# A change to a kernel

A Trainium2 kernel in raw Bass. Each change is traced through the code before it is run; then its result is given, and at the end why.

## The inputs

From the reference program:

~~~python
D_MODEL = 1024
BATCH = 1
SEQ = 256
DEPTH = 2
BLOCK = 128
EPS = 1e-6
NEG = -1e30
MLA_HEADS = 8
MLA_Q_RANK = 256
MLA_KV_RANK = 128
MLA_NOPE = 64
MLA_ROPE = 32
MLA_V = 64
MLA_WIDTH = MLA_HEADS * MLA_V
ROPE_THETA = 10000.0
SWA_HEADS = 8
SWA_KV_HEADS = 2
SWA_GROUP = SWA_HEADS // SWA_KV_HEADS
SWA_HEAD_DIM = 64
SWA_WINDOW = 128
SWA_WIDTH = SWA_HEADS * SWA_HEAD_DIM
SWA_KV_WIDTH = SWA_KV_HEADS * SWA_HEAD_DIM
DIFF_HEADS = 4
DIFF_HEAD_DIM = 64
DIFF_WIDTH = DIFF_HEADS * 2 * DIFF_HEAD_DIM
REL_BUCKETS = 32
REL_MAX_DIST = 128
REL_HEADS = SWA_HEADS + DIFF_HEADS
N_BRANCH = 3
IN_SPLITS = (MLA_Q_RANK, MLA_KV_RANK, MLA_ROPE, MLA_WIDTH,
             SWA_WIDTH, SWA_KV_WIDTH, SWA_KV_WIDTH, SWA_WIDTH,
             DIFF_WIDTH, DIFF_WIDTH, DIFF_WIDTH, DIFF_WIDTH,
             N_BRANCH * D_MODEL)
IN_COLS = sum(IN_SPLITS)
N_EVEN = (DEPTH + 1) // 2
N_ODD = DEPTH // 2
LRU_WIDTH = D_MODEL // 2
LRU_BLOCKS = 8
LRU_BLOCK = LRU_WIDTH // LRU_BLOCKS
TOP_K = 2
def setup_inputs(seed=0):
    out = dict(first_inputs(seed))
    for name, value in second_inputs(seed + 1).items():
        if name != "x":
            out[name + "_2"] = value
    return out
def setup_inputs(seed=0):
    import zlib
    import numpy as np
    out = dict(_drawn_inputs(seed))
    spreads = {}
    factors = {'g_q': 4.65,
     'sink': 8.0,
     'norm_mix_2': 2.936,
     'norm_ffn_2': 2.77,
     'norm_final_2': 8.11,
     'ev_ga_b_2': 8.0,
     'ev_gx_b_2': 8.0,
     'ev_f_b_2': 15.131,
     'od_gate_b_2': 5.156,
     'od_head_norm_2': 4.667}
    for name, (base, spread) in spreads.items():
        noise = np.random.default_rng([zlib.crc32(name.encode()), seed]).standard_normal(out[name].shape)
        drawn = base * np.exp(spread * noise) if base else spread * noise
        out[name] = __import__('jax').numpy.asarray(drawn.astype(out[name].dtype))
    for name, factor in factors.items():
        out[name] = (out[name] * factor).astype(out[name].dtype)
    return out
~~~

## The kernel

This version passes the check below. Parts that the changes do not touch are left out, as marked.

~~~python
from contextlib import ExitStack
import numpy as np
import concourse.bass as bass
from concourse import mybir
F32 = mybir.dt.float32
F32R = mybir.dt.float32r
I32 = mybir.dt.int32
U32 = mybir.dt.uint32
ALU = mybir.AluOpType
ACT = mybir.ActivationFunctionType
AX_X = mybir.AxisListType.X
P = 128
# ... lines 13 to 18 left out
def shape_constants(S):
# ... lines 20 to 44 left out
    before = (j < i)
    flip = np.eye(P)[::-1]
    iota = np.tile(np.arange(P)[None, :], (P, 1))
    out = dict(ident=np.eye(P), onehot=onehot, window=window, cos=cos, sin=sin, rot=rot, causal=causal,
               chunkmask=chunkmask, restart=restart, pick=pick, before=before,
               flip=flip, iota=iota)
# ... lines 51 to 53 left out
        self.known, self.counts = known, {}
    def tick(self, sem, *step, by=1):
        self.counts[sem.name] = self.counts.get(sem.name, 0) + by
        self.counts[(sem.name, *step)] = self.counts[sem.name]
        return by
    def when(self, sem, *step):
        return self.known.get((sem.name, *step), 1)
def two_blocks(nc, A, C, out, known):
    _, S, D = A["x"].shape
    L = A["w_in"].shape[0]
    KD, NT = D // P, S // P
    FF = A["ev_ffn_w1_2"].shape[2]
    NE, _, FE = A["od_exp_w1_2"].shape[1:]
    SLOT, RING = 2176, 6
    ticks = Ticks(known)
    tick, when = ticks.tick, ticks.when
# ... lines 70 to 80 left out
    def sem(name):
        return ctx.enter_context(nc.semaphore(name))
# ... lines 83 to 103 left out
    ident = sb("ident", P)
    mean = {n: sb(f"mean{n}", P) for n in (1024, 256, 128)}
    vecs = sb("vecs", 192)
# ... lines 107 to 113 left out
    sbias = sb("sbias", 2 * NT * S, within=dense)
    probsT = sb("probsT", 2, NT, S, within=dense)
    zeros_sb = split(sbias, 2 * NT * S)[:, 0:512]
    sbias = split(sbias, 2, NT, S)
    tmp = sb("tmp", 2, S, within=dense)
# ... lines 119 to 131 left out
    before, iota = mean[256], mean[128]
    flat = place(3 * KD * S)
    gates = split(flat, 24, S)
    table_up, lines = split(flat[:, 0:12 * 384], 12, 384), flat[:, 4608:5120]
    flip, onehot_sb, window_sb = flat[:, 5120:5248], flat[0:32, 5248:5760], None
    table = place(12, 384)
# ... lines 138 to 141 left out
    rowsA, rowsB = cq_flat[:, 0:P], cq_flat[:, P:2 * P]
# ... lines 143 to 145 left out
    qb, kb, vb = place(4, S), place(S), place(NT, P)
    xin = place(8 * S)
    qkc = split(xin, 8, S)
    xin = split(xin, NT, D)
    qc, kc = qkc[:, 0:4], qkc[:, 4:8]
# ... lines 151 to 154 left out
    ada_sum, ada_product = place(2, S), place(KD, S)
# ... lines 156 to 194 left out
    NA = rows[-1][3]
# ... lines 196 to 199 left out
    NB = rows[-1][3] - NA
    def vec(name, i, n=1):
        a = vec_at[name] + i
        return vecs[:, a:a + n]
# ... lines 204 to 208 left out
    c_act, c_t = few(8), few(8)
    modsum, mod, gain, gpost = few(24), few(24), few(8), few(8)
# ... lines 211 to 213 left out
    lamv, lamp, lame = split(few(4 * L), 4, L), few(2 * L), few(2 * L)
    nlam, gsub = few(L), few(L)
    mx, nmx, den, rden, esink, scl = (split(few(8), 4, 2) for _ in range(6))
    fb, eps = few(1), few(1)
# ... lines 218 to 223 left out
    item_expert, item_count = few(MAXI + 1), few(1)
    ssum = few(2)
# ... lines 226 to 232 stand in the diff
    psum_ready = sem("psum_ready")
    act_step, dve_step = sem("act_step"), sem("dve_step")
    x_ready, h_ready, sq_ready, rstd_ready = sem("x_ready"), sem("h_ready"), sem("sq_ready"), sem("rstd_ready")
    left_hi_ready, left_ready = sem("left_hi_ready"), sem("left_ready")
    piece_hi_ready, piece_ready = sem("piece_hi_ready"), sem("piece_ready")
    lame_ready, root_ready = sem("lame_ready"), sem("root_ready")
    vecs_ready, mod_ready, const_ready = sem("vecs_ready"), sem("mod_ready"), sem("const_ready")
    ada_ready, ada1_ready, ada1_step, modsum_ready, table_ready = \
        sem("ada_ready"), sem("ada1_ready"), sem("ada1_step"), sem("modsum_ready"), sem("table_ready")
# ... lines 242 to 258 left out
    stream = []
    where = {}
    loaded_at = []
    def item(key, src, shape=None, copies=None):
        n = len(stream)
        where[key] = n
        shape = shape or tuple(src.shape[1:])
        assert int(np.prod(shape)) <= SLOT
        at = (n % RING) * SLOT
        tile = split(ring[:, at:at + int(np.prod(shape))], *shape)
        copies = copies(tile) if copies else [(tile, src)]
        stream.append((tile, copies))
        loaded_at.append((loaded_at[n - RING] if n >= RING else 0) + 16 * len(copies))
# ... lines 272 to 283 stand in the diff
                 ("kvb", 1440, 1696), ("zb", 1696, 1952), ("zb1", 1952, 2208), ("qc", 2208, 2464),
                 ("qc1", 2464, 2720), ("kc", 2720, 2976), ("kc1", 2976, 3232), ("vc", 3232, 3488),
                 ("vc1", 3488, 3744), ("zc", 3744, 4000), ("zc1", 4000, 4256)]
        for key, a, b in edges:
# ... lines 288 to 300 left out
            if key == "za1":
# ... lines 302 to 304 left out
                    for k in range(2) for a_, b_, c_, d_ in ((0, 512, 0, HEAD), (512, 768, HEAD, HEAD + ROPE))])
                ukv = A["w_ukv"][l].rearrange("p (h d) -> p h d", d=2 * HEAD)
# ... lines 307 to 315 stand in the diff
                    item(("ada", l + 1, j), cols("w_ada", l + 1, 256 * j, 256 * j + 256))
            item(("gcols", l, i), cols("w_in", l, 4256 + 256 * i, 4512 + 256 * i))
# ... lines 318 to 324 left out
    for n, key in enumerate(EVEN_IN):
# ... lines 326 to 336 left out
    for n, key in enumerate(ODD_IN):
# ... lines 338 to 353 left out
        key, j = pieces[n]
# ... lines 355 to 358 left out
    written, freed_at = {}, {}
    def wrote(*key):
        tick(psum_ready, *key)
        return 1
    def psum(eng, *key):
        eng.wait_ge(psum_ready, when(psum_ready, *key))
        return bank[known.get(("bank", *key), 0)]
# ... lines 366 to 372 left out
    SCALE = {"a": float(HEAD + ROPE) ** -0.5, "b": HEAD ** -0.5, "c": HEAD ** -0.5, "f": HEAD ** -0.5}
# ... lines 374 to 391 left out
    def after(q):
# ... lines 393 to 405 left out
    scratch = nc.dram_tensor("scratch", (12, 512), F32, kind="Internal").ap()
    block = ctx.enter_context(nc.Block())
    @block.tensor
    def _(pe):
# ... lines 410 to 412 left out
        def claim(group, key, freed_by, *step):
            n = order[group][turn[group] % 4]
            turn[group] += 1
            if n in busy:
                pe.wait_ge(busy[n][0], busy[n][1])
            busy[n] = (freed_by, when(freed_by, *step))
            ticks.counts[("bank", *key)] = n
            return bank[n]
        def take(*key):
            n = where[key]
            pe.wait_ge(slot_loaded[n % RING], loaded_at[n])
            return stream[n][0]
        def release(*key):
            freed_at[where[key]] = (psum_ready, ticks.counts["psum_ready"])
        def chunk(key, group, freed_by, step, K, left, right, cols=S, rows=P, base=0, fresh=None):
# ... lines 428 to 434 left out
        def mean_square(key, n, scale, tile=sq, first=0):
            b = claim("gemm", ("ms", *key), rstd_ready, *key)
            for k in range(n):
                pe.wait_ge(sq_ready, when(sq_ready, *key, k))
                m = nc.tensor.matmul(b[:, 0:S], mean[scale], tile[:, first + k], start=(k == 0), stop=(k == n - 1))
            m.then_inc(psum_ready, wrote("ms", *key))
        def project(slot, key, n, freed_by, src=h, K=KD, first=0, fresh=None):
# ... lines 442 to 444 left out
        def project_tokens(slot, key, width, freed_by, src=h, K=KD, a=0):
# ... lines 446 to 450 left out
            m.then_inc(psum_ready, wrote(*key))
        def product(b, left, right, first, last):
# ... lines 453 to 461 left out
        def project_piece(item_key, j, key, freed_by, fresh=None):
# ... lines 463 to 468 left out
            m.then_inc(psum_ready, wrote(*key))
            release_piece(item_key, j)
        def project_tokens_pieces(item_key, key, freed_by):
# ... lines 472 to 476 left out
            for t in range(NT):
                for k in range(KD):
                    m = product(b[:, t * 256:t * 256 + 256],
                                [a[:, k, t * P:t * P + P] for a in (left_hi, left_lo)], [a[:, :, k] for a in w],
                                k == 0, k == KD - 1)
# ... lines 482 to 512 stand in the diff
            .then_inc(psum_ready, wrote("lines"))
        pe.wait_ge(consts_set, when(consts_set, "ones"))
        pe.wait_ge(const_ready, when(const_ready, "lamp"))
        b = claim("gemm", ("lams",), lame_ready, "lame")
        nc.tensor.matmul(b[:, 0:2 * L], ones_sb[0:HEAD, 0:P], lamp[0:HEAD, :], start=True, stop=True)\
            .then_inc(psum_ready, wrote("lams"))
        def scores(u):
# ... lines 520 to 527 left out
            elif br == "c":
                pe.wait_ge(proj_ready, when(proj_ready, "kc", l, i // 2))
            else:
                pe.wait_ge(proj_ready, when(proj_ready, "kf", 3))
                pe.wait_ge(clog_ready, when(clog_ready, "all"))
# ... lines 533 to 551 left out
        def turn_probs(u):
# ... lines 553 to 559 left out
            m.then_inc(psum_ready, wrote("t", br, l, i))
        def values(u):
# ... lines 562 to 579 left out
            m.then_inc(psum_ready, wrote("o", br, l, i))
        def run_units(us, between, ahead=0):
            for u in us[:ahead]:
                scores(u)
            for n in range(len(us) + 2):
# ... lines 585 to 589 left out
                    turn_probs(us[n - 1])
                if n > 1 and us[n - 2][3]:
# ... lines 592 to 598 stand in the diff
                    m = nc.tensor.matmul(b[:, 2 * a + j:2 * a + j + 1], sums[:, a, P * j:P * j + P], ones_sb[:, 0:1],
                                         start=True, stop=True)
# ... lines 601 to 618 stand in the diff
            w = take("ckv", l)
            project(w, ("ckv", l), 1, proj_ready)
            chunk(("kr", l), "gemm", proj_ready, ("kr", l), KD, lambda k: w[:, k, P:2 * P], lambda k: h[:, k])
            release("ckv", l)
            for j in range(2):
                key = "za" + "1" * j
                w = take(key, l)
                project(w, ("za", l), 2, z_ready, first=2 * j)
                release(key, l)
# ... lines 628 to 634 stand in the diff
                chunk(("qn", l, m_), "gemm", proj_ready, ("qn", l, m_), 2,
                      lambda k: w[:, k, P * m_:P * m_ + P], lambda k: cq[:, k])
# ... lines 637 to 648 left out
            for t in range(NT):
                b = claim("gemm", ("va", l, t), proj_ready, "va", l, t)
                nc.tensor.matmul(b, cq[:, 2, P * t:P * t + P], w[:, 1], start=True, stop=True)\
                    .then_inc(psum_ready, wrote("va", l, t))
            release("ukv", l)
            for i in range(2):
                key = "qb" + "1" * i
# ... lines 656 to 661 stand in the diff
            release("kvb", l)
            for name in ("zb", "qc", "kc", "vc", "zc"):
                for j in range(2):
                    w = take(name + "1" * j, l)
                    if name == "vc":
                        project_tokens(w, ("vc", l, j), 256, proj_ready)
# ... lines 668 to 674 stand in the diff
                    slot[0] = take("gcols", l, n // 2)
                chunk(("gcols", l, n), "gemm", tanh_ready, ("gcols", l, n), KD,
# ... lines 677 to 685 left out
            for i in range(4):
                b = claim("gemm", ("ms", "sub", l, i), rstd_ready, "sub", l, i)
                pe.wait_ge(sq_ready, when(sq_ready, "sub", l, i, 0))
                nc.tensor.matmul(b[:, 0:S], mean[128], subsq[:, i], start=True, stop=True)\
                    .then_inc(psum_ready, wrote("ms", "sub", l, i))
# ... lines 691 to 839 left out
        for name, src, ready in (("h", h, None), ("x", x, None)):
# ... lines 841 to 866 left out
        def scatter():
            for r, n in enumerate(SC):
                t, half = divmod(r, 2)
# ... lines 870 to 881 left out
        m.then_inc(item_products, tick(item_products, by=max(span(item_products), 1)))
# ... lines 883 to 946 left out
    def _(act):
        def fetch(s, dst, src, **how):
            act.dma_start(dst, src, **how).then_inc(s, tick(s, by=16))
        for dst, ap, n, end in rows:
# ... lines 951 to 956 stand in the diff
        for n, name in enumerate(("lam_q1", "lam_k1", "lam_q2", "lam_k2")):
            fetch(loaded_bias, lamv[0:HEAD, n], A[name].rearrange("l d -> d l"),
# ... lines 959 to 962 left out
        fetch(loaded_tables, iota8, C["iota"][:, 0:8])
        fetch(loaded_tables, flip, C["flip"])
# ... lines 965 to 988 stand in the diff
                nc.scalar.activation(sq[:, k], src[:, k], ACT.Square).then_inc(sq_ready, tick(sq_ready, *key, k))
                behind(k)
        def piece_upper(n):
# ... lines 992 to 994 left out
            act.wait_ge(slot_loaded[i % RING], loaded_at[i])
# ... lines 996 to 1000 left out
        def left_upper(key, k, src, *ready):
            act.wait_ge(*ready)
            nc.scalar.activation(left_hi[:, k], src, ACT.Copy).then_inc(left_hi_ready, tick(left_hi_ready, *key, k))
# ... lines 1004 to 1007 left out
        def copy_out(key, dst, n=S):
            b = psum(act, *key)
            nc.scalar.activation(dst, b[0:dst.shape[0], 0:n], ACT.Copy).then_inc(proj_ready, tick(proj_ready, *key))
        def half_tanh(key, dst):
            b = psum(act, *key)
            nc.scalar.activation(dst, b[:, 0:S], ACT.Tanh, scale=0.5).then_inc(tanh_ready, tick(tanh_ready, *key))
        def exps(u):
# ... lines 1015 to 1018 left out
            for t in range(NT):
                s = src[:, S * t:S * t + S] if br == "a" else sbias[:, n % 2, t]
                m = nc.scalar.activation(probs[:, n % 4, t], s, ACT.Exp, bias=nmx[:, n % 4, t:t + 1],
                                         scale=SCALE["a"] if br == "a" else 1.0, accum_out=den[:, n % 4, t:t + 1])
# ... lines 1023 to 1052 left out
        def gate_share(l, n):
            half_tanh(("gcols", l, n), gates[:, n])
            if n in ADA_UNIT and l + 1 < L:
                modulation(l + 1, ADA_UNIT[n])
# ... lines 1057 to 1071 stand in the diff
                nc.scalar.activation(sq[:, c], b[:, 0:S], ACT.Square).then_inc(sq_ready, tick(sq_ready, *name))
                copy_out(key, cq[:, c])
            copy_out(("kr", l), krope)
            for c in range(4):
# ... lines 1076 to 1081 stand in the diff
                copy_out(("qr", l, c), qr[:, c])
            for c in range(4):
                copy_out(("kn", l, c), kn[:, c])
            for t in range(NT):
# ... lines 1086 to 1101 stand in the diff
                    .then_inc(proj_ready, tick(proj_ready, "vc", l, j))
            for c in range(4):
                half_tanh(("zc", l, c), z["c"][:, c])
            run_units(units(l), lambda n: gate_share(l, n))
            if l + 1 < L:
                modulation(l + 1, 5)
            for c in range(4):
                root("sub", l, c, slot=c)
# ... lines 1110 to 1132 left out
        for i, (name, dst) in enumerate((("xr", conv[:, :, 3:3 + S]), ("yr", yr), ("qf", qf), ("kf", kf))):
# ... lines 1134 to 1136 left out
            if name == "xr":
# ... lines 1138 to 1141 left out
                nc.scalar.activation(lru_p, lru_p, ACT.Exp, scale=-1.0).then_inc(lru_act, tick(lru_act, "lam"))
# ... lines 1143 to 1164 left out
        nc.scalar.activation(ug, ug, ACT.Sqrt, scale=-1.0).then_inc(lru_act, tick(lru_act, "root"))
# ... lines 1166 to 1213 left out
        nc.scalar.activation(kintra, kintra, ACT.Exp, scale=-1.0).then_inc(gla_act, tick(gla_act, "exp"))
        act.wait_ge(gla_dve, when(gla_dve, "one"))
        nc.scalar.activation(kintra, kintra, ACT.Ln).then_inc(gla_act, tick(gla_act, "ln"))
        for hd in range(4):
# ... lines 1218 to 1222 left out
            for n in range(CHUNKS):
                nc.scalar.activation(kstate[:, hd, 64 * n:64 * n + 64], glog[:, hd, 64 * n:64 * n + 64], ACT.Exp,
                                     scale=-1.0, bias=glog[:, hd, 64 * n + 63:64 * n + 64])\
# ... lines 1226 to 1262 left out
        m.then_inc(item_scalar, tick(item_scalar, by=max(span(item_scalar), 1)))
# ... lines 1264 to 1271 left out
        with act.Fori(0, count) as i:
            for q, (w, blk, half) in enumerate(halves):
# ... lines 1274 to 1280 left out
                for step, n in after(q):
                    if step == "hid":
                        act.wait_ge(item_products, at(item_products, i, "half", nth[3, n, 1]))
# ... lines 1284 to 1293 left out
                    elif step == "xe":
                        for g in range(2):
                            act.wait_ge(item_products, at(item_products, i, "gather", g))
                            nc.scalar.activation(xe_hi[:, 4 * g:4 * g + 4].rearrange("p a b -> p (a b)"), bank[GB[g]],
                                                 ACT.Copy).then_inc(item_scalar, tick(item_scalar, "xe", g))
# ... lines 1299 to 1305 left out
        nc.scalar.activation(ssum, ssum, ACT.Sqrt, scale=1.0 / D, bias=eps).then_inc(last_scalar, tick(last_scalar, "root"))
    @block.vector
    def _(dve):
        V = nc.vector
        def link(m):
            m.then_inc(dve_step, tick(dve_step))
            dve.wait_ge(dve_step, ticks.counts["dve_step"])
        def bank_of(*key):
            return bank[known.get(("bank", *key), 0)]
        V.memset(ones_sb, 1.0).then_inc(consts_set, tick(consts_set, "ones"))
# ... lines 1316 to 1326 stand in the diff
        dve.wait_ge(vecs_ready, when(vecs_ready, "all"))
        link(V.scalar_tensor_tensor(c_act, c_t, 1.0, vec("c", 0, 8), ALU.add, ALU.mult))
        V.tensor_scalar(c_act, c_act, 0.5, None, ALU.mult).then_inc(vecs_ready, tick(vecs_ready, "c_act"))
# ... lines 1330 to 1336 stand in the diff
                dve.wait_ge(slot_loaded[n % RING], loaded_at[n])
                ws.append(stream[n][0])
            for k in range(KD):
                for a in range(2):
                    if k == 0:
                        m = V.tensor_scalar(sums[:, a], ws[a][:, k], c_act[:, k:k + 1], None, ALU.mult)
                    else:
                        dve.wait_ge(dve_step, when(dve_step, "ada", l, i, k - 1, a))
                        m = V.scalar_tensor_tensor(sums[:, a], ws[a][:, k], c_act[:, k:k + 1], sums[:, a],
                                                   ALU.mult, ALU.add)
                    if k < KD - 1:
                        m.then_inc(dve_step, tick(dve_step, "ada", l, i, k, a))
                    else:
                        m.then_inc(ada_ready, tick(ada_ready, l, i))
            for a in range(2):
# ... lines 1352 to 1357 stand in the diff
        V.tensor_tensor(lines[0:12, :], b[0:12, :], window_sb, ALU.add)\
            .then_inc(const_ready, tick(const_ready, "lines"))
        for l in range(L):
            for j in range(2):
                V.tensor_tensor(lamp[0:HEAD, 2 * l + j:2 * l + j + 1], lamv[0:HEAD, 2 * j, l:l + 1],
                                lamv[0:HEAD, 2 * j + 1, l:l + 1], ALU.mult)\
                    .then_inc(const_ready, tick(const_ready, "lamp"))
        dve.wait_ge(lame_ready, when(lame_ready, "lame"))
        for l in range(L):
            link(V.tensor_tensor(nlam[:, l:l + 1], lame[:, 2 * l + 1:2 * l + 2], lame[:, 2 * l:2 * l + 1], ALU.subtract))
# ... lines 1368 to 1374 stand in the diff
                .then_inc(rstd_ready, tick(rstd_ready, *key))
            dve.wait_ge(rstd_ready, when(rstd_ready, *key))
            return rstd[:, slot]
# ... lines 1378 to 1434 left out
        def run_units(us):
            for n in range(len(us) + 2):
                if n < len(us):
                    stats(us[n])
                if 0 < n <= len(us):
                    normalise(us[n - 1])
# ... lines 1441 to 1461 stand in the diff
            dve.wait_ge(proj_ready, when(proj_ready, "ckv", l, 0))
            for c in range(2):
# ... lines 1464 to 1468 left out
            def rotate(key, dst, *name):
# ... lines 1470 to 1472 left out
                V.tensor_tensor(dst, dst, tmp[:, 0], ALU.add).then_inc(rope_ready, tick(rope_ready, *name))
                dve.wait_ge(rope_ready, when(rope_ready, *name))
            rotate(("rotk", l), krope, "k", l)
            for c in range(2):
# ... lines 1477 to 1482 stand in the diff
            for c in range(4):
                r = inverse_root("sub", l, c, slot=c)
                dve.wait_ge(oc_ready, when(oc_ready, "sq", l, c))
                link(V.scalar_tensor_tensor(o["c"][:, c], o["c"][:, c], gsub[:, l:l + 1], r, ALU.mult, ALU.mult))
# ... lines 1487 to 1504 left out
            for c in range(KD):
                V.tensor_tensor(x[:, c], x[:, c], yo[:, c], ALU.add).then_inc(x_ready, tick(x_ready, "l", l, c))
# ... lines 1507 to 1518 left out
        def normed(key, weights, parts=False):
# ... lines 1520 to 1760 left out
        m.then_inc(item_vector, tick(item_vector, by=max(span(item_vector), 1)))
# ... lines 1762 to 1764 left out
        def add(r, sem):
            t, half = divmod(r, 2)
            a = acc[:, t, 512 * half:512 * half + 512]
            V.tensor_tensor(a, bank[(2, 3, 6, 7)[r]], a, ALU.add).then_inc(sem, tick(sem, "add", r))
# ... lines 1769 to 1812 left out
                .then_inc(last_vector, tick(last_vector, "out", t))
# ... lines 1814 to 1845 stand in the diff
            w, blk, half = halves[q]
            dst = ring_slot(q)
            if w == 2:
                src, dst = w2[e, 2 * blk + half], split(dst, 2, D)
# ... lines 1850 to 1857 stand in the diff
                sp.dma_start(tile, src).then_inc(slot_loaded[n % RING], 16)
        sp.wait_ge(psum_ready, when(psum_ready, "ms", "gla", 3))
        for q in range(ERING - 2):
            load(0, q)
        sp.wait_ge(psum_ready, when(psum_ready, "odout", KD - 1))
        for q in range(ERING - 2, ERING):
            load(0, q)
        sp.wait_ge(route_ready, when(route_ready, "items"))
# ... lines 1866 to 1868 left out
        with sp.Fori(0, count - 1) as i:
            e, following = expert(i), expert(i + 1)
            for q in range(NH):
                sp.wait_ge(item_vector, at(item_vector, i, "lo", q))
# ... lines 1873 to 1877 left out
        for q in range(NH - ERING):
            sp.wait_ge(item_vector, at(item_vector, count, "lo", q, items=-1))
            load(e, q + ERING)
        for t in range(NT):
            sp.wait_ge(last_vector, when(last_vector, "out", t))
            sp.dma_start(out[0, P * t:P * t + P, :], acc[:, t]).then_inc(stored, tick(stored, by=16))
        sp.wait_ge(stored, ticks.counts["stored"])
# ... lines 1885 to 1892 left out
def kernel(**inputs):
# ... lines 1894 to 1898 left out
    for _ in range(3):
        nc = bacc.Bacc("TRN2", target_bir_lowering=False, num_devices=1)
        A = {n: nc.dram_tensor(f"in_{n}", a.shape, mybir.dt.from_np(a.dtype), kind="ExternalInput").ap()
             for n, a in arrays.items()}
        C = {n: nc.dram_tensor(f"const_{n}", a.shape, F32, kind="ExternalInput").ap() for n, a in constants.items()}
# ... lines 1904 to 1908 left out
~~~

## The check

Each version is built for the chip and then run in the instruction-level simulator with its race detector on. The run must end, and the outputs must be finite and agree with the reference within bounds. A version can fail by a data race, a semaphore race, a deadlock, NaN or inf, wrong values, a read of memory that it has not written, or a refusal by the build. The simulator fills memory that was never written with NaN and refuses most reads of bytes that still belong to an earlier tile. The race detector takes semaphore waits and drains, with what follows from them, as order. Queue order serves between TensorE's matmuls and transposes, except in the row-tile case below; on another engine it does not order a compute instruction's write after an earlier compute instruction's read, whatever the distance. It also counts as data races, when nothing orders them, two engines on one PSUM bank and 32-partition quadrant, reads included; two matmuls from different row tiles of one tiling mode into one bank and quadrant; and two Pool instructions in which different Q7 cores both read or both write the same 16 partitions, the cores being counted from each operand's start partition. A wait on an engine's compute instruction covers its earlier compute instructions. Most reads of SBUF or PSUM bytes last written under another tensor's name are refused, padding included.

## Change 1, to the kernel above

~~~diff
--- before.py
+++ after.py
@@ -226,7 +226,7 @@
     loaded_rows, loaded_bias, loaded_tables = sem("loaded_rows"), sem("loaded_bias"), sem("loaded_tables")
     loaded_block2 = sem("loaded_block2")
     loaded_gla, loaded_moe = sem("loaded_gla"), sem("loaded_moe")
-    x_in = sem("x_in")
+    x_in, ident_in = sem("x_in"), sem("ident_in")
     lines_out, table_in = sem("lines_out"), sem("table_in")
     slot_loaded = [sem(f"slot_loaded{i}") for i in range(RING)]
     consts_set, rows_ready = sem("consts_set"), sem("rows_ready")
@@ -272,12 +272,14 @@
     def cols(name, l, a, b, k=None):
         w = A[name][l]
         return w.rearrange("(k p) n -> p k n", p=P)[:, :, a:b]
-    ADA_ORDER, ADA_VECTOR = (0, 4, 1, 5, 2, 3), 4
-    ADA_AFTER = ("za1", "qb", "zb", "qc")
+    ADA_FIRST = (0, 3, 1, 2)
+    ADA_VECTOR, ADA_POOL = (0, 1, 2), [(0, 3), (0, 4), (0, 5)] + [(l, i) for l in range(1, L) for i in range(6)]
+    ADA_AFTER = [("ckv", 0, 8), ("za1", 0, 9), ("qb", 0, 10), ("kvb", 0, 11), ("zb1", 1, 0), ("qc1", 1, 1),
+                 ("kc1", 1, 2), ("vc1", 1, 3)]
     ADA_UNIT = {1: 1, 7: 2, 13: 3, 19: 4}
     for l in range(L):
         if l == 0:
-            for i in ADA_ORDER:
+            for i in ADA_FIRST:
                 for j in (2 * i, 2 * i + 1):
                     item(("ada", l, j), cols("w_ada", l, 256 * j, 256 * j + 256))
         edges = [("cq", 0, 256), ("ckv", 256, 416), ("za", 416, 672), ("za1", 672, 928), ("qb", 928, 1440),
@@ -307,9 +309,9 @@
                 item(("ukv", l), None, (2, 512), lambda tile: [
                     (tile[:, j].rearrange("p (h d) -> p h d", h=8), ukv[:, :, HEAD * j:HEAD * j + HEAD])
                     for j in range(2)])
-            if key in ADA_AFTER and l + 1 < L:
-                j = ADA_AFTER.index(key)
-                item(("ada", l + 1, j), cols("w_ada", l + 1, 256 * j, 256 * j + 256))
+            for after, ahead, j in ADA_AFTER:
+                if after == key and l + ahead < L and (l == 0 or ahead):
+                    item(("ada", l + ahead, j), cols("w_ada", l + ahead, 256 * j, 256 * j + 256))
         for i in range(12):
             if i % 3 == 0 and l + 1 < L:
                 for j in range(4 + 2 * i // 3, 6 + 2 * i // 3):
@@ -482,31 +484,21 @@
             m.then_inc(psum_ready, wrote(*key))
             for j in range(2):
                 release_piece(item_key, j)
-        pe.wait_ge(x_in, when(x_in, "ident"))
+        pe.wait_ge(ident_in, when(ident_in, "all"))
+        pe.wait_ge(loaded_rows, when(loaded_rows, "all"))
+        b = claim("gemm", ("vecs",), vecs_ready, "all")
+        nc.tensor.transpose(b[:, 0:NA], rowsA[0:NA, :], ident[0:NA, 0:NA])
+        m = nc.tensor.transpose(b[:, NA:NA + NB], rowsB[0:NB, :], ident[0:NB, 0:NB])
+        m.then_inc(psum_ready, wrote("vecs"))
+        pe.wait_ge(x_in, when(x_in, "x"))
         for t in range(NT):
             for g in range(2):
                 b = claim("gemm", ("xT", t, g), x_ready, "in", t, g)
                 for c in range(4):
                     m = nc.tensor.transpose(b[:, P * c:P * c + P], xin[:, t, (4 * g + c) * P:(4 * g + c) * P + P], ident)
                 m.then_inc(psum_ready, wrote("xT", t, g))
-        pe.wait_ge(loaded_rows, when(loaded_rows, "all"))
-        b = claim("gemm", ("vecs",), vecs_ready, "all")
-        nc.tensor.transpose(b[:, 0:NA], rowsA[0:NA, :], ident[0:NA, 0:NA])
-        m = nc.tensor.transpose(b[:, NA:NA + NB], rowsB[0:NB, :], ident[0:NB, 0:NB])
-        m.then_inc(psum_ready, wrote("vecs"))
-        def modulation_direct(l, i):
-            b = claim("gemm", ("mod", l, i), modsum_ready, l, i)
-            for a in range(2):
-                w = take("ada", l, 2 * i + a)
-                for j in range(2):
-                    for k in range(KD):
-                        m = nc.tensor.matmul(b[:, 2 * a + j:2 * a + j + 1], w[:, k, P * j:P * j + P],
-                                             c_act[:, k:k + 1], start=(k == 0), stop=(k == KD - 1))
-            m.then_inc(psum_ready, wrote("mod", l, i))
-            for a in range(2):
-                release("ada", l, 2 * i + a)
-        pe.wait_ge(vecs_ready, when(vecs_ready, "c_act"))
-        modulation_direct(0, 4)
+        pe.wait_ge(consts_set, when(consts_set, "mean"))
+        mean_square(("pre", 0), KD, 1024)
         pe.wait_ge(loaded_bias, when(loaded_bias, "all"))
         b = claim("gemm", ("lines",), const_ready, "lines")
         nc.tensor.matmul(b[0:12, :], rel_bias_sb, onehot_sb, start=True, stop=True)\
@@ -592,7 +584,7 @@
                     values(us[n - 2])
         def modulation(l, i):
             b = claim("gemm", ("mod", l, i), modsum_ready, l, i)
-            ready, sums = (ada1_ready, ada_sum) if l else (ada_ready, tmp if i % 2 == 0 else ada_sum)
+            ready, sums = (ada1_ready, ada_sum) if (l, i) in ADA_POOL else (ada_ready, (tmp, sbias[:, 0], tmp)[i])
             pe.wait_ge(ready, when(ready, l, i))
             for a in range(2):
                 for j in range(2):
@@ -601,18 +593,10 @@
             m.then_inc(psum_ready, wrote("mod", l, i))
         for l in range(L):
             if l == 0:
-                modulation(0, 0)
-                modulation_direct(0, 5)
-                for i in (1, 2, 3):
+                for i in (0, 3, 1, 2):
                     modulation(0, i)
-            mean_square(("pre", l), KD, 1024)
-            if l == 0:
-                pe.wait_ge(table_in, when(table_in, "all"))
-                pe.wait_ge(loaded_tables, when(loaded_tables, "all"))
-                for i in range(12):
-                    b = claim("gemm", ("table", i), table_ready, "table", i)
-                    nc.tensor.matmul(b[:, 0:384], flip, table_up[:, i], start=True, stop=True)\
-                        .then_inc(psum_ready, wrote("table", i))
+            else:
+                mean_square(("pre", l), KD, 1024)
             w = take("cq", l)
             project(w, ("cq", l), 2, proj_ready, fresh=("pre", l))
             release("cq", l)
@@ -628,7 +612,14 @@
             mean_square(("q", l), 2, 256)
             mean_square(("kv", l), 1, 128, first=2)
             pe.wait_ge(proj_ready, when(proj_ready, "kr", l))
+            pe.wait_ge(loaded_tables, when(loaded_tables, "all"))
             chunk(("rotk", l), "gemm", rope_ready, ("k", l), 1, lambda k: rot, lambda k: krope)
+            if l == 0:
+                pe.wait_ge(table_in, when(table_in, "all"))
+                for i in range(12):
+                    b = claim("gemm", ("table", i), table_ready, "table", i)
+                    nc.tensor.matmul(b[:, 0:384], flip, table_up[:, i], start=True, stop=True)\
+                        .then_inc(psum_ready, wrote("table", i))
             w = take("uq", l)
             pe.wait_ge(cn_ready, when(cn_ready, "q", l, 1))
             for m_ in range(4):
@@ -656,6 +647,8 @@
                 w = take(key, l)
                 project(w, ("qb", l), 2, proj_ready, first=2 * i)
                 release(key, l)
+            if l == 0:
+                modulation(0, 4)
             w = take("kvb", l)
             project(w, ("kb", l), 1, proj_ready)
             project_tokens(w, ("vb", l), P, proj_ready, a=P)
@@ -668,7 +661,9 @@
                     else:
                         project(w, (name, l), 2, z_ready if name[0] == "z" else proj_ready, first=2 * j)
                     release(name + "1" * j, l)
-                if name == "qc" and l + 1 < L:
+                if name == "zb" and l == 0:
+                    modulation(0, 5)
+                if name == "kc" and l + 1 < L:
                     modulation(l + 1, 0)
             def gate_share(n):
                 if n % 2 == 0:
@@ -951,6 +946,9 @@
             base = end - n if dst is rowsA else end - n - NA
             fetch(loaded_rows, dst[base:base + n, :], ap)
         ticks.counts[("loaded_rows", "all")] = ticks.counts["loaded_rows"]
+        act.wait_ge(consts_set, when(consts_set, "eps"))
+        act.wait_ge(vecs_ready, when(vecs_ready, "all"))
+        nc.scalar.activation(c_t, vec("c", 0, 8), ACT.Tanh, scale=0.5).then_inc(act_step, tick(act_step, "c"))
         fetch(loaded_bias, rel_bias_sb, A["rel_bias"])
         fetch(loaded_bias, onehot_sb, C["onehot"])
         fetch(loaded_bias, window_sb, C["window"])
@@ -965,24 +963,12 @@
         for dst, name in ((rot, "rot"), (cos, "cos"), (sin, "sin")):
             fetch(loaded_tables, dst, C[name])
         ticks.counts[("loaded_tables", "all")] = ticks.counts["loaded_tables"]
-        act.wait_ge(consts_set, when(consts_set, "eps"))
-        act.wait_ge(vecs_ready, when(vecs_ready, "all"))
-        nc.scalar.activation(c_t, vec("c", 0, 8), ACT.Tanh, scale=0.5).then_inc(act_step, tick(act_step, "c"))
         def modulation(l, i):
             b = psum(act, "mod", l, i)
             if l > 0:
                 act.wait_ge(mod_ready, when(mod_ready, "mod", l - 1))
             nc.scalar.activation(modsum[:, 4 * i:4 * i + 4], b[:, 0:4], ACT.Copy)\
                 .then_inc(modsum_ready, tick(modsum_ready, l, i))
-        modulation(0, 4)
-        act.wait_ge(const_ready, when(const_ready, "lines"))
-        act.dma_start(scratch, lines[0:12, :]).then_inc(lines_out, tick(lines_out, "all", by=16))
-        b = psum(act, "lams")
-        nc.scalar.activation(lame, b[:, 0:2 * L], ACT.Exp).then_inc(lame_ready, tick(lame_ready, "lame"))
-        act.wait_ge(lines_out, when(lines_out, "all"))
-        shifted = bass.AP(tensor=scratch.tensor, offset=0, ap=[[1, P], [512, 12], [1, 384]])
-        act.dma_start(table_up, shifted).then_inc(table_in, tick(table_in, "all", by=16))
-        act.wait_ge(loaded_tables, when(loaded_tables, "all"))
         def squares(key, n, src, ready, behind=lambda k: None):
             for k in range(n):
                 act.wait_ge(*ready(k))
@@ -1057,15 +1043,19 @@
         for l in range(L):
             squares(("pre", l), KD, x, lambda k: (x_ready, when(x_ready, "in", NT - 1, 1) if l == 0 else
                                                   when(x_ready, "l", l - 1, k)))
-            if l == 0:
-                for i in (0, 5, 1, 2, 3):
-                    modulation(l, i)
             root("pre", l)
             if l == 0:
-                for i in range(12):
-                    b = psum(act, "table", i)
-                    nc.scalar.activation(table[:, i], b[:, 0:384], ACT.Copy)\
-                        .then_inc(table_ready, tick(table_ready, "table", i))
+                modulation(0, 0)
+                act.wait_ge(const_ready, when(const_ready, "lines"))
+                act.dma_start(scratch, lines[0:12, :]).then_inc(lines_out, tick(lines_out, "all", by=16))
+                b = psum(act, "lams")
+                nc.scalar.activation(lame, b[:, 0:2 * L], ACT.Exp).then_inc(lame_ready, tick(lame_ready, "lame"))
+                modulation(0, 3)
+                modulation(0, 1)
+                act.wait_ge(lines_out, when(lines_out, "all"))
+                shifted = bass.AP(tensor=scratch.tensor, offset=0, ap=[[1, P], [512, 12], [1, 384]])
+                act.dma_start(table_up, shifted).then_inc(table_in, tick(table_in, "all", by=16))
+                modulation(0, 2)
             for c, key in enumerate((("cq", l, 0), ("cq", l, 1), ("ckv", l, 0))):
                 b = psum(act, *key)
                 name = ("q", l, c) if c < 2 else ("kv", l, 0)
@@ -1076,6 +1066,11 @@
                 half_tanh(("za", l, c), z["a"][:, c])
             root("q", l, slot=1)
             root("kv", l, slot=2)
+            if l == 0:
+                for i in range(12):
+                    b = psum(act, "table", i)
+                    nc.scalar.activation(table[:, i], b[:, 0:384], ACT.Copy)\
+                        .then_inc(table_ready, tick(table_ready, "table", i))
             for c in range(4):
                 copy_out(("qn", l, c), qn[:, c])
             for c in range(2):
@@ -1086,16 +1081,20 @@
                 copy_out(("va", l, t), va[:, t], n=512)
             for c in range(4):
                 copy_out(("qb", l, c), qb[:, c])
+            if l == 0:
+                modulation(0, 4)
             copy_out(("kb", l, 0), kb)
             copy_out(("vb", l), vb.rearrange("p a b -> p (a b)"))
             for c in range(4):
                 half_tanh(("zb", l, c), z["b"][:, c])
+            if l == 0:
+                modulation(0, 5)
             for c in range(4):
                 copy_out(("qc", l, c), qc[:, c])
+            for c in range(4):
+                copy_out(("kc", l, c), kc[:, c])
             if l + 1 < L:
                 modulation(l + 1, 0)
-            for c in range(4):
-                copy_out(("kc", l, c), kc[:, c])
             for j in range(2):
                 b = psum(act, "vc", l, j)
                 nc.scalar.activation(vc[:, :, 256 * j:256 * j + 256], b.rearrange("p (t n) -> p t n", t=NT), ACT.Copy)\
@@ -1316,11 +1315,6 @@
         V.memset(eps, EPS).then_inc(consts_set, tick(consts_set, "eps"))
         for n in mean:
             V.memset(mean[n], 1.0 / n).then_inc(consts_set, tick(consts_set, "mean"))
-        for t in range(NT):
-            for g in range(2):
-                b = psum(dve, "xT", t, g)
-                V.tensor_copy(x[:, 4 * g:4 * g + 4, P * t:P * t + P], b.rearrange("p (c n) -> p c n", n=P))\
-                    .then_inc(x_ready, tick(x_ready, "in", t, g))
         b = psum(dve, "vecs")
         V.tensor_copy(vecs[:, 0:NA + NB], b[:, 0:NA + NB]).then_inc(vecs_ready, tick(vecs_ready, "all"))
         dve.wait_ge(act_step, when(act_step, "c"))
@@ -1330,7 +1324,7 @@
         def modulation(l, i):
             if i > 1:
                 dve.wait_ge(psum_ready, when(psum_ready, "mod", l, i - 2))
-            sums = tmp if i % 2 == 0 else ada_sum
+            sums = (tmp, sbias[:, 0], tmp)[i]
             ws = []
             for a in range(2):
                 n = where["ada", l, 2 * i + a]
@@ -1352,6 +1346,11 @@
                 freed_at[where["ada", l, 2 * i + a]] = (ada_ready, ticks.counts["ada_ready"])
         dve.wait_ge(vecs_ready, when(vecs_ready, "c_act"))
         modulation(0, 0)
+        for t in range(NT):
+            for g in range(2):
+                b = psum(dve, "xT", t, g)
+                V.tensor_copy(x[:, 4 * g:4 * g + 4, P * t:P * t + P], b.rearrange("p (c n) -> p c n", n=P))\
+                    .then_inc(x_ready, tick(x_ready, "in", t, g))
         modulation(0, 1)
         b = psum(dve, "lines")
         dve.wait_ge(loaded_bias, when(loaded_bias, "all"))
@@ -1368,7 +1367,6 @@
             V.tensor_scalar(nlam[:, l:l + 1], nlam[:, l:l + 1], -lam_init(l), None, ALU.add)
             V.tensor_scalar(gsub[:, l:l + 1], vec("g_sub", l), 1.0 - lam_init(l), None, ALU.mult)\
                 .then_inc(dve_step, tick(dve_step, "lam"))
-        dve.wait_ge(loaded_tables, when(loaded_tables, "all"))
         def inverse_root(*key, slot=0):
             dve.wait_ge(root_ready, when(root_ready, *key))
             V.reciprocal(rstd[:, slot], rstd[:, slot])\
@@ -1441,21 +1439,38 @@
                 if n > 1 and us[n - 2][3]:
                     output(us[n - 2])
         for l in range(L):
+            def gate_gain():
+                dve.wait_ge(modsum_ready, when(modsum_ready, l, 5))
+                V.tensor_tensor(mod[:, 16:24], modsum[:, 16:24], vec("b_ada", 24 * l + 16, 8), ALU.add)\
+                    .then_inc(mod_ready, tick(mod_ready, "mod", l))
+                dve.wait_ge(mod_ready, when(mod_ready, "mod", l))
+                V.tensor_tensor(gpost, mod[:, 16:24], vec("g_post", 8 * l, 8), ALU.mult)
+            def shift_gain():
+                dve.wait_ge(modsum_ready, when(modsum_ready, l, 2 if l == 0 else 3))
+                link(V.tensor_tensor(mod[:, 0:16], modsum[:, 0:16], vec("b_ada", 24 * l, 16), ALU.add))
+                link(V.scalar_tensor_tensor(gain, mod[:, 8:16], 1.0, vec("g_pre", 8 * l, 8), ALU.add, ALU.mult))
             if l == 0:
-                for i in range(2, ADA_VECTOR):
-                    modulation(l, i)
-            dve.wait_ge(modsum_ready, when(modsum_ready, l, ADA_ORDER[-1] if l == 0 else 5))
-            V.tensor_tensor(mod, modsum, vec("b_ada", 24 * l, 24), ALU.add).then_inc(mod_ready, tick(mod_ready, "mod", l))
-            dve.wait_ge(mod_ready, when(mod_ready, "mod", l))
-            V.tensor_tensor(gpost, mod[:, 16:24], vec("g_post", 8 * l, 8), ALU.mult)
-            link(V.scalar_tensor_tensor(gain, mod[:, 8:16], 1.0, vec("g_pre", 8 * l, 8), ALU.add, ALU.mult))
-            r = inverse_root("pre", l)
-            for k in range(KD):
-                m = V.scalar_tensor_tensor(h[:, k], x[:, k], gain[:, k:k + 1], r, ALU.mult, ALU.mult)
-            link(m)
-            for k in range(KD):
-                V.tensor_scalar(h[:, k], h[:, k], mod[:, k:k + 1], None, ALU.add)\
-                    .then_inc(h_ready, tick(h_ready, "pre", l, k))
+                r = inverse_root("pre", l)
+                for k in range(KD):
+                    m = V.tensor_tensor(h[:, k], x[:, k], r, ALU.mult)
+                m.then_inc(dve_step, tick(dve_step, "xr"))
+                modulation(l, 2)
+                dve.wait_ge(dve_step, when(dve_step, "xr"))
+                shift_gain()
+                for k in range(KD):
+                    V.tensor_scalar(h[:, k], h[:, k], gain[:, k:k + 1], mod[:, k:k + 1], ALU.mult, ALU.add)\
+                        .then_inc(h_ready, tick(h_ready, "pre", l, k))
+                dve.wait_ge(loaded_tables, when(loaded_tables, "all"))
+            else:
+                shift_gain()
+                gate_gain()
+                r = inverse_root("pre", l)
+                for k in range(KD):
+                    m = V.scalar_tensor_tensor(h[:, k], x[:, k], gain[:, k:k + 1], r, ALU.mult, ALU.mult)
+                link(m)
+                for k in range(KD):
+                    V.tensor_scalar(h[:, k], h[:, k], mod[:, k:k + 1], None, ALU.add)\
+                        .then_inc(h_ready, tick(h_ready, "pre", l, k))
             for c in range(4):
                 gate("za", z["a"][:, c], l, c)
             r = inverse_root("q", l, slot=1)
@@ -1477,6 +1492,8 @@
                 rotate(("rotq", l, c), qr[:, c], "q", l, c)
             for c in range(4):
                 gate("zb", z["b"][:, c], l, c)
+            if l == 0:
+                gate_gain()
             for c in range(4):
                 gate("zc", z["c"][:, c], l, c)
             run_units(units(l))
@@ -1814,32 +1831,29 @@
     @block.gpsimd
     def _(pool_engine):
         pool_engine.wait_ge(vecs_ready, when(vecs_ready, "c_act"))
-        pool_engine.wait_ge(psum_ready, when(psum_ready, "mod", 0, ADA_VECTOR - 1))
         G = nc.gpsimd
-        for l in range(1, L):
-            for i in range(6):
-                if i > 0:
-                    pool_engine.wait_ge(psum_ready, when(psum_ready, "mod", l, i - 1))
-                for a in range(2):
-                    n = where["ada", l, 2 * i + a]
-                    pool_engine.wait_ge(slot_loaded[n % RING], loaded_at[n])
-                    w = stream[n][0]
-                    if "ada1_ready" in ticks.counts:
-                        pool_engine.wait_ge(ada1_ready, ticks.counts["ada1_ready"])
-                    G.tensor_tensor(ada_product, w, c_act.unsqueeze(2).broadcast_to([P, KD, 256]), ALU.mult)\
-                        .then_inc(ada1_step, tick(ada1_step, "product", l, i, a))
-                    freed_at[n] = (ada1_step, ticks.counts["ada1_step"])
-                    for half in (4, 2):
-                        pool_engine.wait_ge(ada1_step, ticks.counts["ada1_step"])
-                        G.tensor_tensor(ada_product[:, 0:half], ada_product[:, 0:half], ada_product[:, half:2 * half],
-                                        ALU.add).then_inc(ada1_step, tick(ada1_step))
+        for n_, (l, i) in enumerate(ADA_POOL):
+            if n_ > 0:
+                pool_engine.wait_ge(psum_ready, when(psum_ready, "mod", *ADA_POOL[n_ - 1]))
+            for a in range(2):
+                n = where["ada", l, 2 * i + a]
+                pool_engine.wait_ge(slot_loaded[n % RING], loaded_at[n])
+                w = stream[n][0]
+                if "ada1_ready" in ticks.counts:
+                    pool_engine.wait_ge(ada1_ready, ticks.counts["ada1_ready"])
+                G.tensor_tensor(ada_product, w, c_act.unsqueeze(2).broadcast_to([P, KD, 256]), ALU.mult)\
+                    .then_inc(ada1_step, tick(ada1_step, "product", l, i, a))
+                freed_at[n] = (ada1_step, ticks.counts["ada1_step"])
+                for half in (4, 2):
                     pool_engine.wait_ge(ada1_step, ticks.counts["ada1_step"])
-                    G.tensor_tensor(ada_sum[:, a], ada_product[:, 0], ada_product[:, 1], ALU.add)\
-                        .then_inc(ada1_ready, tick(ada1_ready, l, i))
+                    G.tensor_tensor(ada_product[:, 0:half], ada_product[:, 0:half], ada_product[:, half:2 * half],
+                                    ALU.add).then_inc(ada1_step, tick(ada1_step))
+                pool_engine.wait_ge(ada1_step, ticks.counts["ada1_step"])
+                G.tensor_tensor(ada_sum[:, a], ada_product[:, 0], ada_product[:, 1], ALU.add)\
+                    .then_inc(ada1_ready, tick(ada1_ready, l, i))
     @block.sync
     def _(sp):
-        sp.dma_start(xin, A["x"][0].rearrange("(t p) d -> p t d", p=P)).then_inc(x_in, tick(x_in, "x", by=16))
-        sp.dma_start(ident, C["ident"]).then_inc(x_in, tick(x_in, "ident", by=16))
+        sp.dma_start(ident, C["ident"]).then_inc(ident_in, tick(ident_in, "all", by=16))
         w13 = {w: A[f"od_exp_w{w}_2"].rearrange("l e (a k p) f -> (l e) a p k f", a=2, p=P) for w in (1, 3)}
         w2 = A["od_exp_w2_2"].rearrange("l e (a k p) n -> (l e) a p k n", k=2, p=P)
         def load(e, q):
@@ -1850,8 +1864,9 @@
             else:
                 src, dst = w13[w][e, half][:, :, BLK * blk:BLK * blk + BLK], split(dst, 4, BLK)
             sp.dma_start(dst, src).then_inc(expert_loaded[q % ERING], 16)
-        sp.wait_ge(loaded_rows, when(loaded_rows, "all"))
         for n, (_, copies) in enumerate(stream):
+            if n == 4:
+                sp.dma_start(xin, A["x"][0].rearrange("(t p) d -> p t d", p=P)).then_inc(x_in, tick(x_in, "x", by=16))
             if n >= RING:
                 sp.wait_ge(*freed_at[n - RING])
             for tile, src in copies:
~~~

### Trace

1. Hunks in order.
- `ident_in` is a new semaphore, separate from `x_in`.
- Stream: the first ada items follow `ADA_FIRST = (0, 3, 1, 2)`. (0,4), (0,5) and layer 1's first four items are interleaved by `ADA_AFTER`.
- PE prologue: vecs transposes, then xT, then `mean_square(("pre", 0))`. The direct modulations are gone.
- PE modulation: sums come from `ada_sum`, `tmp` or `sbias[:, 0]`. Table matmuls follow rotk. mod(0,4) follows qb, mod(0,5) follows zb, mod(1,0) follows kc.
- ACT: same re-sequencing, and its `loaded_tables` wait is removed.
- DVE: the x copies follow modulation(0,0), `shift_gain` and `gate_gain` are split, and h is formed differently at l=0.
- Pool: walks `ADA_POOL`.
- SP: `xin` is loaded at n == 4, and the `loaded_rows` wait is removed.

2. Stream indices. n=0,1 are ada(0,0/1), 2,3 are ada(0,6/7), 4,5 are ada(0,2/3), 6,7 are ada(0,4/5), 8 is cq, 9 is ckv, 10 is ada(0,8). Is any chunk missing or doubled? Layer 0: 0..7 come from `ADA_FIRST`, 8..11 from `ADA_AFTER` with ahead 0. Layer 1 (L=2): 0..3 from `ADA_AFTER`, 4..11 from gcols at i = 0, 3, 6, 9. At l=1, `l + ahead < L and (l == 0 or ahead)` is false for every entry. Complete. Whether lines 288-306 reach the new loop for ckv and kvb is left out. The loop name `after` is rebound by `def after(q)` further down, before its uses.

3. Ring of 6. n=6,7 wait on `freed_at[0]`, `freed_at[1]`, set by DVE modulation(0,0). n=8,9 wait on Pool's (0,3) products. n=10,11 wait on DVE modulation(0,1). n=12,13 wait on modulation(0,2), whose slots 6,7 need only modulation(0,0). Every `freed_at` is filled before the sync block is traced. No cycle here.

4. Prologue banks (gemm, four in rotation, numbered by turn). vecs 0; xT 1,2,3,0; ms pre 1; lines 2; lams 3; mod00 0; mod03 1; mod01 2; mod02 3; cq 0. Could a claim wait on something later? mod03 needs `rstd_ready("pre",0)`. DVE reaches that after `lame_ready`, and ACT gives lame after modulation(0,0) and const lines. PE issued mod00 before mod03, so ACT can proceed. DVE's lines copy needs ms pre issued ahead of it on PE, which needs ACT's squares, which need `x_ready`, which DVE gives before modulation(0,1). mod01 waits const lines and mod02 waits lame. cq waits modsum(0,0). All are met.

5. DVE modulation(0,2) sits after `inverse_root`. It waits `psum_ready` for mod(0,0), so `tmp` has been read. It needs n=6,7, already releasable. PE mod(0,2) then waits `ada_ready(0,2)`, ACT copies, and `shift_gain` waits `modsum_ready(l, 2)`. ACT's order is 0,3,1,2, so the fourth tick covers modsum[:,0:16]. That closes the partial-mod question.

6. Buffers of the sums. i=0 and i=2 use `tmp`; i=1 uses `sbias[:, 0]`, shape [P,2,256], the same shape as `tmp`. DVE and PE use identical tuples. `tmp` is next used by rotate, after modsum(0,2), hence after PE's read. sbias is next written in stats, also later. `zeros_sb` names the same 512 columns; no memset of it stands among the opening memsets, and its later writer is left out. `ada_sum` now belongs to Pool alone, so removing the start wait on mod(0,3) leaves no DVE writer to race.

7. Pool. First (0,3): waits c_act and slots 2,3. Each later entry waits the preceding entry's mod on PE before rewriting `ada_sum`. Within an entry, a=1 waits `ada1_ready` before rewriting `ada_product`. Each add waits `ada1_step`, as the Trainium skill's "GPSIMD Engine Reference" demands where Q7 cores differ. These operands also keep to their own partitions.

8. Middle deadlock test. Pool(0,4) waits psum mod(0,3), then ada8 (n=10) and ada9 (after za1). Pool(0,5) waits mod(0,4), which PE issues after qb1; the qb items do not need ada10 freed. A load six places after ada10 waits for Pool(0,5), falling around qc. PE mod(0,5) comes after zb1 and needs only ada11, which follows kvb. ada(1,0) follows zb1, and Pool takes it after mod(0,5). PE mod(1,0) stands after kc1. ada(1,2), after kc1, waits for Pool(1,1), which waits for mod(1,0); that needs no item six places beyond. It closes without a cycle.

9. ACT against PE order: qb, mod04, kb, vb, zb, mod05, qc, kc, mod10, vc on both. ACT's mod(1,0) also waits `mod_ready("mod",0)`. DVE ticks this in `gate_gain` after the zb gates and modsum(0,5). ACT has already done mod05, and the zb gates need only earlier tanh and rotations. Met. The tick also follows DVE's `shift_gain`, whose links cover its modsum reads, so ACT may overwrite modsum.

10. DVE h at l=0. `x[:, k]` times r: r follows `rstd_ready`, itself behind PE's ms, ACT's squares and `x_ready`, so x is visible. The wait on "xr" orders the in-place second pass. "VectorE: DVE Perf Modes" warns that DRAIN does not protect a same-engine scalar read; the links on mod and gain supply the waits. Two fp32 pointer scalars share a dtype, so `tensor_scalar` is legal. The value is x·r·gain + mod, as before.

11. `gpost` is written with no increment. Is its later read covered? At l=0 the sub normalisation's link waits on a later DVE instruction, covering it. At l=1, `inverse_root`'s `rstd_ready` wait follows. Overwriting at l=1 comes after `mod_ready`'s wait, which covers the old reads.

12. Tables. PE waits `loaded_tables` before rotk, its first use of rot; flip's use comes later still. `table_in` is waited before the table matmuls. ACT's DMA of `table_up` waits `lines_out`. ACT drains the tables after root q and kv; PE issues them after those mean squares and after rotk, which DVE can finish without the table. DVE waits `loaded_tables` before any rotation. ACT no longer waits it: its visible work up to the rotations reads no table. flat is rewritten by gate_share only after ACT consumed PE's table products.

13. Inputs. `ident` is waited by `ident_in` (16) and `xin` by `x_in` (16), each with one DMA, so no shared count. rows are waited by PE itself. `mean` is waited through `consts_set` before ms pre, and `ones` before lams. c_t's Tanh moves ahead of the fetches but keeps both waits.

14. Weighing. No fault stands in the printed lines. The riskiest new access is `sbias[:, 0]` as modulation scratch, closed by `dve.wait_ge(modsum_ready, when(modsum_ready, l, 2 ...))` ahead of any stats. Remaining doubt lies in the left-out item-building lines and in `zeros_sb`. A pass is the forecast.

Verdict before the run: it passes the check (chance of passing: 82 in 100).

### Result

The version passed the check. It also gave the right result on a Trainium2 chip.

## Why change 1 passed

A near version failed with a semaphore race:

~~~text
SemaphoreRace: SP (I-11898) increments semaphore 106:x_in from 16 to 32 and is not ordered after PE (I-53)'s wait for it >= 16, which can be met by SP (I-11893) (incremented it to 16) and also by this update: on hardware the wait may pass after either.
~~~

From that version to this one (the hunks that bear on the fault; 7 others are left out):

~~~diff
--- before.py
+++ after.py
@@ -227,5 +227,5 @@
     loaded_block2 = sem("loaded_block2")
     loaded_gla, loaded_moe = sem("loaded_gla"), sem("loaded_moe")
-    x_in = sem("x_in")
+    x_in, ident_in = sem("x_in"), sem("ident_in")
     lines_out, table_in = sem("lines_out"), sem("table_in")
     slot_loaded = [sem(f"slot_loaded{i}") for i in range(RING)]
@@ -660,8 +662,7 @@
                         project(w, (name, l), 2, z_ready if name[0] == "z" else proj_ready, first=2 * j)
                     release(name + "1" * j, l)
-                if name == "kc" and l == 0:
-                    modulation(0, 4)
+                if name == "zb" and l == 0:
                     modulation(0, 5)
-                if name == "zc" and l + 1 < L:
+                if name == "kc" and l + 1 < L:
                     modulation(l + 1, 0)
             def gate_share(n):
~~~

The easiest place to break is the input handshake. In the kernel before change 1, SP issued `xin` and then `ident`, both on `x_in`, and PE waited for `when(x_in, "ident")`. That was the full count of 32, so both DMAs had to finish.

Change 1 puts `ident` first and moves `xin` behind four stream loads (`if n == 4:`). The near version kept one semaphore. `ident` raised it to 16 (I-11893), and four single-copy loads fit between that and `xin` (I-11898), which raised it from 16 to 32. PE's wait for `ident` (I-53) asked for >= 16. SP waits on nothing in between, because `if n >= RING` starts at n = 6. So `xin`'s increments could meet PE's wait before `ident` had landed.

The message states the deciding rule: a wait must not be open to a different, unordered update. The "DMA: Bandwidth & Descriptors" page of the Trainium skill warns likewise of two DMAs in flight sharing one semaphore.

Here `pe.wait_ge(ident_in, when(ident_in, "all"))` counts only the `ident` DMA. `x_in` counts only `xin`, with its own wait before the xT transposes. The other printed lines that differ move modulation steps on PE; the message names none of them.

The trace in hindsight. The forecast was right. Step 13 decided it: "each with one DMA, so no shared count" is the fact whose absence the near version's message reports. Step 14 ranked the `sbias[:, 0]` scratch as riskiest instead; the near version's message does not concern it, and the pass shows no fault there.

Step 8 is false in "needs only ada11": PE's `modulation(0, 5)` rests on Pool's sums of items `2 * i + a`, that is ada 10 and 11. The conclusion stands, since item 10 follows `qb`.

Steps 2, 6 and 12 leaned on left-out lines: the item-building code, the writer of `zeros_sb` and ACT work not printed. The pass settles those doubts for this version in the simulator; the chip run gave the right result too.

To carry over. When a change reorders DMAs that share a semaphore, or moves a wait from the full count to a partial one, check whether the later DMA's increments could meet the earlier wait, and whether each now has its own semaphore or the later DMA is ordered after that wait or after the increments it counted.
